# A change to a kernel

A Trainium2 kernel in raw Bass for eight cores. Each change is traced through the code before it is run; then its result is given, and at the end why.

## The inputs

From the reference program:

~~~python
D_MODEL = 2048
BATCH = 4
SEQ = 2048
DEPTH = 1
DEC_BATCH = 128
DEC_SEQ = 4
D_A = D_MODEL // 2
D_B = D_MODEL - D_A
DK = 128
H_A = D_A // DK
DV = D_A // H_A
CONV_W = 3
N_META = 16
CHUNK = 64
D_FF = -(-8 * D_MODEL // (3 * 256)) * 256
ALPHA = (2 * DEPTH) ** 0.25
BETA = (8 * DEPTH) ** -0.25
LN_EPS = 1e-5
RMS_EPS = 1e-6
N_IN = 2 * H_A * DK + 2 * H_A * DV + 3 * D_B
def setup_inputs(seed: int = 0) -> dict:
    key = jax.random.key(seed)
    ks = jax.random.split(key, 24)
    nrm = lambda i, shape: jax.random.normal(ks[i], shape, jnp.float32)
    col_scale = jnp.concatenate([
        jnp.ones((2 * H_A * DK,)),
        jnp.full((H_A * DV,), BETA),
        jnp.ones((H_A * DV + 2 * D_B,)),
        jnp.full((D_B,), BETA),
    ]).astype(jnp.float32)
    return {
        "x_prompt": nrm(0, (BATCH, SEQ, D_MODEL)),
        "x_sample": nrm(1, (DEC_BATCH, DEC_SEQ, D_MODEL)),
        "state_hgrn": 0.5 * nrm(2, (DEPTH, DEC_BATCH, H_A, DK, DV)),
        "state_conv": nrm(3, (DEPTH, DEC_BATCH, CONV_W - 1, D_B)),
        "meta_tokens": nrm(4, (N_META, D_MODEL)),
        "ln0_g": 1.0 + 0.02 * nrm(5, (D_MODEL,)),
        "ln0_b": 0.02 * nrm(6, (D_MODEL,)),
        "w_in": nrm(7, (DEPTH, D_MODEL, N_IN)) * D_MODEL ** -0.5 * col_scale,
        "b_f": 0.1 * nrm(8, (DEPTH, H_A * DK)),
        "lb_param": 0.1 * nrm(9, (DEPTH + 1, H_A * DK)),
        "gnorm_g": 1.0 + 0.02 * nrm(10, (DEPTH, H_A * DV)),
        "conv_w": nrm(11, (DEPTH, CONV_W, D_B)) * CONV_W ** -0.5,
        "w_o": nrm(12, (DEPTH, D_MODEL, D_MODEL)) * D_MODEL ** -0.5 * BETA,
        "ln1_g": 1.0 + 0.02 * nrm(13, (DEPTH, D_MODEL)),
        "ln1_b": 0.02 * nrm(14, (DEPTH, D_MODEL)),
        "w_gate": nrm(15, (DEPTH, D_MODEL, D_FF)) * D_MODEL ** -0.5,
        "w_up": nrm(16, (DEPTH, D_MODEL, D_FF)) * D_MODEL ** -0.5,
        "w_down": nrm(17, (DEPTH, D_FF, D_MODEL)) * D_FF ** -0.5 * BETA,
        "ln2_g": 1.0 + 0.02 * nrm(18, (DEPTH, D_MODEL)),
        "ln2_b": 0.02 * nrm(19, (DEPTH, D_MODEL)),
    }
~~~

## The kernel

This version passes the check below. Parts that the changes do not touch are left out, as marked.

~~~python
import os
import numpy as np
from contextlib import ExitStack
import concourse.bass as bass
import concourse.mybir as mybir
from concourse.bass_utils import run_bass_kernel_spmd
F32 = mybir.dt.float32
BF16 = mybir.dt.bfloat16
AF = mybir.ActivationFunctionType
ALU = mybir.AluOpType
D = 2048
KC = 16
NH = 8
DFF = 5632
NIN = 7168
ALPHA = 2.0 ** 0.25
LN_EPS = 1e-5
RMS_EPS = 1e-6
TO = 1090
OC = 2
SC = 1026
TP = 1040
NSLOT = 3
SLOTW = 4096
OWN_GROUPS = [(0, 512), (512, 1024), (1024, 1090)]
PRE_GROUPS = [(0, 512), (512, 1024), (1024, 1040)]
H_GROUPS = [(2, 365), (365, 728), (728, 1090)]
OWN_TILES = [(OC + 128 * j, 128) for j in range(8)] + [(SC, 64)]
# ... lines 29 to 52 left out
class Sig:
    def __init__(self, sem, keys, step=1):
        self.sem = sem
        self.at = {k: step * (i + 1) for i, k in enumerate(keys)}
    def part(self, first, n):
        p = Sig(self.sem, ())
        p.at = {i: self.at[first + i] for i in range(n)}
        return p
def ffn_steps():
    steps = [("gu", 0, 0), ("gu", 0, 1)]
    for g in range(1, NFG):
# ... lines 64 to 66 left out
        steps.append(("gu", g, 1))
    steps.append(("dn", NFG - 1, 0))
    return steps
# ... lines 70 to 79 stand in the diff
    units = []
    for u in range(4):
        units.append(("col", 256, "w_in", 1024 + 256 * u))
    for u in range(4):
        units.append(("col", 256, "w_in", 2048 + 256 * u))
    for H in range(2):
# ... lines 86 to 93 left out
        for j in range(4 * H, 4 * H + 4):
            units.append(("col", 128, "w_in", 5120 + 128 * j))
            units.append(("col", 128, "w_in", 6144 + 128 * j))
            units.append(("col", 128, "w_in", 4096 + 128 * j))
    for n in range(8):
# ... lines 99 to 106 stand in the diff
                    units.append(("row", 2048, "w_down", 512 * gg + 256 * v))
    return units
UNITS = weight_units()
U_V = 4
# ... lines 111 to 126 stand in the diff
def build_nc():
    nc = bass.Bass("TRN2", target_bir_lowering=False)
    def din(name, shape):
        return nc.dram_tensor(name, shape, F32, kind="ExternalInput").ap()
    def dout(name, shape):
        return nc.dram_tensor(name, shape, F32, kind="ExternalOutput").ap()
# ... lines 133 to 135 left out
    w_gate = din("w_gate", [D, DFF]); w_up = din("w_up", [D, DFF]); w_down = din("w_down", [DFF, D])
    ln0_g = din("ln0_g", [D]); ln0_b = din("ln0_b", [D]); ln1_g = din("ln1_g", [D]); ln1_b = din("ln1_b", [D])
# ... lines 138 to 143 left out
    mats = {"w_in": w_in, "w_o": w_o, "w_gate": w_gate, "w_up": w_up, "w_down": w_down}
    es = ExitStack()
    with es:
        def sb(name, shape, dt=F32):
            return es.enter_context(nc.sbuf_tensor(name, shape, dt))
        arA = sb("arA", [128, KC * TO], BF16)
        arB = sb("arB", [128, KC * TO], BF16)
        NC_W = 17564
        arC = sb("arC", [128, NC_W], F32)
# ... lines 153 to 155 left out
        Sf = sb("Sf", [128, NH, 128], F32)
        Sb = sb("Sb", [128, NH, 128], BF16)
        cst = sb("cst", [128, NCONST], F32)
        identb = sb("identb", [128, 128], BF16)
# ... lines 160 to 163 left out
        lp = sb("lp", [128, 2, NH], F32)
        C1o = sb("C1o", [128, NH, 8], F32); C2o = sb("C2o", [128, NH, 8], F32)
        C1p = sb("C1p", [128, NH, 9], F32); C2p = sb("C2p", [128, NH, 9], F32)
# ... lines 167 to 172 stand in the diff
        ps = es.enter_context(nc.psum_tensor("ps", [128, 8, 512], F32))
        psb = ps[:].bitcast(BF16)
        xnT_pre = arA[:, 0:KC * TP].rearrange("p (k t) -> p k t", k=KC)
        aT = arA[:].rearrange("p (k t) -> p k t", k=KC)
        xnT = arB[:].rearrange("p (k t) -> p k t", k=KC)
        hT = xnT
# ... lines 179 to 194 left out
        resid = [arC[:, 2048 * j:2048 * (j + 1)] for j in range(8)] + [rsamp[:]]
        Sin = [misc[:, 512 * i:512 * (i + 1)].rearrange("p (h v) -> p h v", h=4) for i in range(4)]
        Sjb = [misc[:, 2048 + 256 * i:2048 + 256 * (i + 1)].bitcast(BF16).rearrange("p (h v) -> p h v", h=4) for i in range(4)]
        lnA = misc[:, 0:2048]; lnB = misc[:, 2048:4096]
# ... lines 199 to 204 stand in the diff
        gsq = misc[:, 3584:4096]
        gon = misc[:, 4096:4608]
# ... lines 207 to 225 left out
        noml = cols[:, 56:64]
        g0c = cols[:, 64:80]; b0c = cols[:, 80:96]; g1c = cols[:, 96:112]; b1c = cols[:, 112:128]
# ... lines 228 to 237 stand in the diff
        def sem(name):
            return es.enter_context(nc.semaphore(name))
        def sig(name, keys, step=1):
            return Sig(sem(name), list(keys), step)
# ... lines 242 to 246 left out
        bar = sem("bar")
        ld_cst = sem("ld_cst"); ld_vec = sem("ld_vec"); ld_sc = sem("ld_sc")
        vec_t = sem("vec_t"); vec_c = sem("vec_c"); lb_d = sem("lb_d"); lb_a = sem("lb_a"); omlf_d = sem("omlf_d")
        cols_d = sem("cols_d"); masks = sem("masks"); sct_t = sem("sct_t"); sct_a = sem("sct_a"); sf0 = sem("sf0")
        ld_x = [sem("ld_x%d" % i) for i in range(4)]
# ... lines 252 to 258 stand in the diff
        pv_fm = sig("pv_fm", range(18)); pv_ev = sig("pv_ev", range(18))
        ps_t = sig("ps_t", range(9)); ps_ka = sig("ps_ka", range(9)); ps_kv = sig("ps_kv", range(9))
        ps_tm = sig("ps_tm", range(9)); ps_S = sig("ps_S", range(9))
# ... lines 262 to 275 left out
        a_rs = sig("a_rs", gla9); a_on = sig("a_on", gla9); a_out = sig("a_out", gla9)
        a_si = sig("a_si", range(2)); a_ks = sig("a_ks", range(2))
        st_sp = sem("st_sp")
# ... lines 279 to 291 stand in the diff
        ld_s3 = [sem("ld_s3%d" % i) for i in range(4)]; st_s3 = [sem("st_s3%d" % i) for i in range(4)]; st_y2 = [sem("st_y2%d" % i) for i in range(2)]
        u_km = sig("u_km", range(16)); u_kv = sig("u_kv", range(16)); u_de = sig("u_de", range(16)); u_S = sig("u_S", range(16))
        y_bn = ln_bn.part(NLN + 9, 9); y_mv = ln_mv.part(NLN + 9, 9); y_lg = ln_lg.part(NLN + 9, 9); y_rs = ln_rs.part(NLN + 9, 9)
        y_nb = ln_nb.part(NLN + 9, 9); y_xn = ln_xn.part(NLN + 9, 10); y_g = n_gs.part(9, 10); y_b = n_bs.part(9, 8)
        st_y = sem("st_y")
        unit_done = {}
# ... lines 298 to 300 left out
        for H in range(2):
            for i in range(4):
# ... lines 303 to 306 left out
                unit_done[U_H[H] + 14 + 3 * i] = (b_fm, 4 * H + i)
            for i in range(2):
# ... lines 309 to 315 stand in the diff
            ffn_unit[(kind, g, half)] = u
            if kind == "gu":
# ... lines 318 to 322 left out
            u += n
        def barrier(e, k):
# ... lines 325 to 331 stand in the diff
        def tensor_program(e):
            def fm(wv, cb, xT, groups, banks):
# ... lines 334 to 346 left out
            def ln_transposes(src, R, b0):
                ins = None
                for kb in range(KC):
                    ins = e.transpose(out=ps[:, b0 + kb // 4, (kb % 4) * 128:(kb % 4) * 128 + R],
                                      in_=src[:R, kb * 128:(kb + 1) * 128], identity=ident[:R, :R])
                return ins
            def ln0_T(t):
# ... lines 354 to 358 left out
                ln_transposes(xst[ln_slot(t)], LN_ROWS[t], ln_bank(t)).then_inc(ln_T.sem)
            e.wait_ge(ld_cst, 16)
            e.wait_ge(ld_vec, 128)
            e.transpose(out=ps[:, 1, 0:120], in_=vecs[0:120, :], identity=ident[:120, :120]).then_inc(vec_t)
# ... lines 363 to 372 left out
            for h in range(NH):
                u = h // 2
                w_wait(e, u)
                if h > 0:
                    e.wait_ge(pz_sg.sem, pz_sg.at[h - 1])
                fm(unit_view(u), 128 * (h % 2), xnT_pre, PRE_GROUPS, [0, 1, 2]).then_inc(pz_fm.sem)
# ... lines 379 to 383 left out
            for half in range(2):
                for ti, (c0, R) in enumerate(PRE_TILES):
                    n = 9 * half + ti
                    if ti == 0:
                        w_wait(e, U_V + 2 * half)
                        w_wait(e, U_V + 2 * half + 1)
                    if n >= 3:
                        e.wait_ge(pv_ev.sem, pv_ev.at[n - 3])
                    v_tile([unit_view(U_V + 2 * half), unit_view(U_V + 2 * half + 1)], xnT_pre, c0, R, n % 3).then_inc(pv_fm.sem)
# ... lines 393 to 489 left out
            for H in range(2):
                b = U_H[H]
                for i in range(4):
                    h = 4 * H + i
                    w_wait(e, b + 2 * i)
# ... lines 495 to 499 left out
                    fm(unit_view(b + 2 * i), 0, xnT, OWN_GROUPS, [0, 1, 2]).then_inc(z_fm.sem)
                    w_wait(e, b + 2 * i + 1)
                    if i > 0:
                        e.wait_ge(q_si.sem, q_si.at[(h - 1, 1)])
                    fm(unit_view(b + 2 * i + 1), 0, xnT, OWN_GROUPS, [3, 4, 5]).then_inc(q_fm.sem)
                w_wait(e, b + 8)
                w_wait(e, b + 9)
                for ti, (c0, R) in enumerate(OWN_TILES):
                    if ti >= 2:
                        e.wait_ge(v_ev.sem, v_ev.at[(H, ti - 2)])
                    v_tile([unit_view(b + 8), unit_view(b + 9)], xnT, c0, R, 6 + ti % 2).then_inc(v_fm.sem)
                for i in range(4):
                    h = 4 * H + i
                    if i % 2 == 0:
                        w_wait(e, b + 10 + i // 2)
# ... lines 515 to 520 left out
                    fm(unit_view(b + 10 + i // 2), 128 * (i % 2), xnT, OWN_GROUPS, [0, 1, 2] if i % 2 == 0 else [3, 4, 5]).then_inc(g_fm.sem)
# ... lines 522 to 524 left out
                for jj in range(4):
                    j = 4 * H + jj
                    w_wait(e, b + 12 + 3 * jj)
                    if jj > 0:
                        e.wait_ge(b_y.sem, b_y.at[j - 1])
                    fm(unit_view(b + 12 + 3 * jj), 0, xnT, OWN_GROUPS, [0, 1, 2]).then_inc(c_fm.sem)
                    gla_piece(H, 3 * jj + 1)
                    w_wait(e, b + 13 + 3 * jj)
                    e.wait_ge(c_ev.sem, c_ev.at[j])
                    fm(unit_view(b + 13 + 3 * jj), 0, xnT, OWN_GROUPS, [0, 1, 2]).then_inc(x_fm.sem)
                    gla_piece(H, 3 * jj + 2)
                    w_wait(e, b + 14 + 3 * jj)
                    e.wait_ge(x_u.sem, x_u.at[j])
                    fm(unit_view(b + 14 + 3 * jj), 0, xnT, OWN_GROUPS, [0, 1, 2]).then_inc(b_fm.sem)
# ... lines 539 to 544 left out
            e.wait_ge(a_out.sem, a_out.at[(1, 8)])
            for j in range(8):
# ... lines 547 to 571 stand in the diff
                    e.wait_ge(u_S.sem, u_S.at[j - 1])
                for h in range(NH):
                    ins = e.matmul(ps[:, 6 + h // 4, (h % 4) * 128:(h % 4 + 1) * 128], lhsT=km3[:64, h, :],
                                   rhs=vs_all[:64, h * 128:(h + 1) * 128], start=True, stop=True)
# ... lines 576 to 599 stand in the diff
                chunks = [(g - 1, kc) for kc in range(4)] if last else []
                chunks += [(g, kc) for kc in range(4)]
                for i in range(len(chunks) // 2):
                    w_wait(e, ud + i)
                e.wait_ge(f_ac.sem, f_ac.at[12 * g + 11])
                for x in range(36):
                    m = dn_first(g) + x
                    n, t = dn_tile(x, last)
                    c0, R = OWN_TILES[t]
                    if m == 74:
                        e.wait_ge(u_S.sem, u_S.at[15])
                    if m >= 4:
                        e.wait_ge(f_ad.sem, f_ad.at[m - 2 if m < 74 else m - 4])
                    elif m >= 2:
                        e.wait_ge(f_ad.sem, f_ad.at[m - 2])
                    for i, (gg, kc) in enumerate(chunks):
                        ins = e.matmul(ps[:R, dn_bank(m), :], lhsT=actT[gg % 2][:, kc, c0:c0 + R],
                                       rhs=unit_view(ud + i // 2)[:, i % 2, 512 * n:512 * (n + 1)],
# ... lines 618 to 624 left out
        def scalar_program(e):
            def act(out, in_, func, scale=1.0, bias=0.0):
                return e.activation(out=out, in_=in_, func=func, bias=bias, scale=scale)
            def rstd(sm, mv, R, mv_sig, lg_sig, rs_sig, t):
                e.wait_ge(mv_sig.sem, mv_sig.at[t])
                act(sm[:R, 2:3], mv[:R, 1:2], AF.Ln, bias=LN_EPS).then_inc(lg_sig.sem)
                e.wait_ge(lg_sig.sem, lg_sig.at[t])
                act(sm[:R, 0:1], sm[:R, 2:3], AF.Exp, scale=-0.5).then_inc(rs_sig.sem)
            def ln0_norm(t):
# ... lines 634 to 637 left out
                act(xt[:R], xt[:R], AF.Identity, scale=sm_[q][:R, 0:1], bias=sm_[q][:R, 1:2]).then_inc(ln_xn.sem)
            def ln_evac(dstT, pieces, b0, gc, bc):
                ins = None
                for kb in range(KC):
                    if (kb // 4) % 2 == 0:
                        for (r0, nr, c0) in pieces:
                            o = (kb % 4) * 128 + r0
                            ins = act(dstT[:, kb, c0:c0 + nr], ps[:, b0 + kb // 4, o:o + nr], AF.Identity,
                                      scale=gc[:, kb:kb + 1], bias=bc[:, kb:kb + 1])
                return ins
            def ln0_evac(t):
                e.wait_ge(ln_T.sem, ln_T.at[t])
                ln_evac(xnT_pre if t < 9 else xnT, ln_pieces(t), ln_bank(t), g0c, b0c).then_inc(ln_ea.sem)
# ... lines 651 to 662 left out
            act(scT.rearrange("p j s -> p (j s)"), ps[:, 0, 0:256], AF.Copy).then_inc(sct_a)
# ... lines 664 to 669 left out
            for h in range(NH):
# ... lines 671 to 681 left out
                act(tt[1][:, 16:TP], tt[0][:, 16:TP], AF.Ln, scale=nomlf[:, h:h + 1], bias=1.0).then_inc(pz_ln.sem)
# ... lines 683 to 762 left out
            def samp_copy(H, j):
                sl, n = j % 4, 16 * H + j
                e.wait_ge(ld_si[sl], 16 * (n // 4 + 1))
                if n >= 4:
                    e.wait_ge(si_o.sem, n - 3)
                act(Sjb[sl], Sin[sl], AF.Copy).then_inc(si_b.sem)
# ... lines 769 to 794 left out
            for H in range(2):
                for i in range(4):
                    head(H, i)
                for ti, (c0, R) in enumerate(OWN_TILES):
                    e.wait_ge(v_fm.sem, v_fm.at[(H, ti)])
                    act(v_tok[:R, ti, 0:512], ps[:R, 6 + ti % 2, 0:512], AF.Copy).then_inc(v_ev.sem)
# ... lines 801 to 808 left out
                for jj in range(4):
# ... lines 810 to 820 left out
                    act(ulast_s[:, j, :].rearrange("p (s t) -> p s t", t=2),
                        tt[2][:, 0:96].rearrange("p (s t) -> p s t", t=6)[:, :, 4:6], AF.Copy).then_inc(x_ul.sem)
                    gla_piece(H, 3 * jj + 3)
            e.wait_ge(f_t1, 1)
            act(cout2, ps[:2, 0:2, :].rearrange("p b c -> p (b c)"), AF.Copy).then_inc(f_c1)
            e.wait_ge(f_t2, 1)
            act(cout, ps[:32, 2:4, :].rearrange("p b c -> p (b c)"), AF.Copy).then_inc(f_c2)
            barrier(e, 2)
# ... lines 829 to 853 stand in the diff
                e.wait_ge(y_rs.sem, y_rs.at[t])
                act(sm_[q][:R, 1:2], sm_[q][:R, 3:4], AF.Copy, scale=sm_[q][:R, 0:1]).then_inc(y_nb.sem)
                e.wait_ge(y_nb.sem, y_nb.at[t])
                for a0, a1 in LN2_PARTS[t]:
                    act(resid[t][:R, a0:a1], resid[t][:R, a0:a1], AF.Identity,
                        scale=sm_[q][:R, 0:1], bias=sm_[q][:R, 1:2]).then_inc(y_xn.sem)
        def vector_program(e):
            def tensor(out, in0, in1, op):
                return e.tensor_tensor(out=out, in0=in0, in1=in1, op=op)
            def scalar(out, in0, s1, op0, s2=None, op1=None):
                if op1 is None:
                    return e.tensor_scalar(out=out, in0=in0, scalar1=s1, scalar2=None, op0=op0)
                return e.tensor_scalar(out=out, in0=in0, scalar1=s1, scalar2=s2, op0=op0, op1=op1)
            def fused(out, in0, s, in1, op0, op1):
                return e.scalar_tensor_tensor(out=out, in0=in0, scalar=s, in1=in1, op0=op0, op1=op1)
            def stats(src, R, q, t, bn_sig, mv_sig):
                for i in range(4):
                    ins = e.bn_stats(out=stt_[q][:R, i, :], in_=src[:R, i * 512:(i + 1) * 512])
                ins.then_inc(bn_sig.sem)
                e.wait_ge(bn_sig.sem, bn_sig.at[t])
                e.bn_aggr(out=mv_[q][:R, :], in_=stt_[q][:R].rearrange("p a b -> p (a b)")).then_inc(mv_sig.sem)
            def neg_mean(R, q, t, mv_sig, rs_sig, nb_sig):
                e.wait_ge(mv_sig.sem, mv_sig.at[t])
                e.wait_ge(rs_sig.sem, rs_sig.at[t])
                fused(sm_[q][:R, 1:2], mv_[q][:R, 0:1], -1.0, sm_[q][:R, 0:1], ALU.mult, ALU.mult).then_inc(nb_sig.sem)
            def ln0_stats(t):
                q, R = t % 4, LN_ROWS[t]
                e.wait_ge(ld_x[ln_slot(t)], 16 * (len(ln_prev_in_slot(t)) + 1))
                stats(xst[ln_slot(t)], R, q, t, ln_bn, ln_mv)
# ... lines 883 to 889 stand in the diff
                    if (kb // 4) % 2 == 1:
                        for (r0, nr, c0) in pieces:
                            o = (kb % 4) * 128 + r0
                            ins = scalar(dstT[:, kb, c0:c0 + nr], ps[:, b0 + kb // 4, o:o + nr], gc[:, kb:kb + 1], ALU.mult,
                                         s2=bc[:, kb:kb + 1], op1=ALU.add)
                return ins
            def ln0_evac(t):
                e.wait_ge(ln_T.sem, ln_T.at[t])
                ln_evac(xnT_pre if t < 9 else xnT, ln_pieces(t), ln_bank(t), g0c, b0c).then_inc(ln_ed.sem)
# ... lines 899 to 913 left out
            e.memset(Sf[:], 0.0).then_inc(sf0)
# ... lines 915 to 925 left out
            for h in range(NH):
# ... lines 927 to 932 left out
                e.tensor_tensor_scan(out=tt[2][:, 0:TP], data0=mask_pre[:, :], data1=tt[1][:, 0:TP],
                                     initial=0.0, op0=ALU.mult, op1=ALU.add).then_inc(pz_b.sem)
# ... lines 935 to 941 left out
                fused(ka_pre[:, h, 16:TP], tt[0][:, 16:TP], omlf[:, h:h + 1], tt[3][:, 16:TP], ALU.mult, ALU.mult).then_inc(pz_ka.sem)
# ... lines 943 to 1041 left out
            for H in range(2):
# ... lines 1043 to 1050 left out
                for jj in range(4):
# ... lines 1052 to 1070 left out
                    fused(cv[:, 0:1024], U[:, 1:1025], cw[:, j, 1:2], cv[:, 0:1024], ALU.mult, ALU.add).then_inc(x_t2.sem)
# ... lines 1072 to 1075 left out
                    fused(cvs, Us[:, :, 1:5], cw[:, j, 1:2], cvs, ALU.mult, ALU.add).then_inc(x_s1.sem)
                    e.wait_ge(x_s1.sem, x_s1.at[j])
                    fused(cvs, Us[:, :, 0:4], cw[:, j, 0:1], cvs, ALU.mult, ALU.add).then_inc(x_cv.sem)
# ... lines 1079 to 1081 left out
                    tensor(aT[:, 8 + j, OC + 510:OC + 1022], ps[:, 1, 0:512], cv[:, 510:1022], ALU.mult)
                    tensor(aT[:, 8 + j, OC + 1022:OC + 1024], ps[:, 2, 0:2], cv[:, 1022:1024], ALU.mult)
# ... lines 1084 to 1150 stand in the diff
                return e.bn_stats(out=stt_[t % 4][:R, n, :], in_=resid[t][:R, n * 512:(n + 1) * 512])
            def ln2_gain(t):
                R = OWN_TILES[t][1]
                for i, (a0, a1) in enumerate(LN2_PARTS[t]):
                    e.wait_ge(y_xn.sem, y_xn.at[t + i])
                    tensor(resid[t][:R, a0:a1], resid[t][:R, a0:a1], lnA[:R, a0:a1], ALU.mult).then_inc(y_g.sem)
            def down(g):
                if g > 0:
                    e.wait_ge(f_ad.sem, f_ad.at[dn_first(g) - 1])
# ... lines 1160 to 1162 left out
            def down_last():
                first = dn_first(NFG - 1)
                e.wait_ge(f_ad.sem, f_ad.at[first - 1])
                e.wait_ge(ld_A, 48)
                for t in range(9):
# ... lines 1168 to 1176 left out
                    e.bn_aggr(out=mv_[q][:R, :], in_=stt_[q][:R].rearrange("p a b -> p (a b)")).then_inc(y_ag.sem)
                    e.wait_ge(y_ag.sem, y_ag.at[t])
                    scalar(sm_[q][:R, 3:4], mv_[q][:R, 0:1], -1.0, ALU.mult).then_inc(y_mv.sem)
                ln2_gain(8)
                e.wait_ge(ld_B, 48)
                for i, (a0, a1) in enumerate(LN2_PARTS[8]):
                    e.wait_ge(y_g.sem, y_g.at[8 + i])
                    tensor(resid[8][:64, a0:a1], resid[8][:64, a0:a1], lnB[:64, a0:a1], ALU.add).then_inc(y_bl.sem)
# ... lines 1185 to 1190 left out
                    down_last()
        def gpsimd_program(e):
# ... lines 1193 to 1204 stand in the diff
            e.wait_ge(masks, 2)
            e.memset(mask_own[:, OC:OC + 1024].rearrange("p (c t) -> p c t", t=128)[:, :, 0:1], 0.0)
            e.memset(mask_own[:, SC:SC + 64].rearrange("p (c t) -> p c t", t=4)[:, :, 0:1], 0.0)
# ... lines 1208 to 1221 stand in the diff
                e.tensor_tensor(out=resid[t][:R], in0=resid[t][:R], in1=lnB[:R], op=ALU.add).then_inc(y_b.sem)
        def sync_program(e):
            for t in range(NLN):
                before = ln_prev_in_slot(t)
                if before:
                    e.wait_ge(ln_T.sem, ln_T.at[before[-1]])
                e.dma_start(out=xst[ln_slot(t)][:LN_ROWS[t]], in_=xsrc[t]).then_inc(ld_x[ln_slot(t)], 16)
            barrier(e, 1)
            for H in range(2):
                for j in range(16):
# ... lines 1232 to 1234 left out
                    if j == 4:
                        e.wait_ge(a_S.sem, a_S.at[(H, 7)])
                        e.dma_start(out=s_p[4 * H:4 * H + 4].rearrange("h k v -> k h v"), in_=Sf[:, 4 * H:4 * H + 4, :]).then_inc(st_sp, 16)
# ... lines 1238 to 1240 left out
            e.wait_ge(f_c2, 1)
            e.dma_start(out=c_s, in_=cout).then_inc(st_c, 16)
# ... lines 1243 to 1258 stand in the diff
                        e.wait_ge(st_s3[j % 4], 16 * (j // 4))
                    e.dma_start(out=Sin3[j % 4], in_=sh[j].rearrange("h k v -> k h v")).then_inc(ld_s3[j % 4], 16)
# ... lines 1261 to 1265 left out
            e.dma_start(out=lnA, in_=ln2_g.partition_broadcast(128)).then_inc(ld_A, 16)
            e.dma_start(out=lnB, in_=ln2_b.partition_broadcast(128)).then_inc(ld_B, 16)
            for t in range(8):
                e.wait_ge(y_b.sem, y_b.at[t])
                e.dma_start(out=ydst[t], in_=resid[t]).then_inc(st_y, 16)
            for i, (a0, a1) in enumerate(LN2_PARTS[8]):
                e.wait_ge(y_bl.sem, y_bl.at[i])
                e.dma_start(out=y_samp[:, a0:a1], in_=resid[8][:64, a0:a1]).then_inc(st_y2[i], 16)
# ... lines 1274 to 1341 left out
    R = res.results
# ... lines 1343 to 1358 left out
~~~

## The check

Each version is built for the chip and then run in the instruction-level simulator with its race detector on. The run must end, and the outputs must be finite and agree with the reference within bounds. A version can fail by a data race, a semaphore race, a deadlock, NaN or inf, wrong values, a read of memory that it has not written, or a refusal by the build. The simulator fills memory that was never written with NaN and refuses most reads of bytes that still belong to an earlier tile.

## Change 1, to the kernel above

~~~diff
--- before.py
+++ after.py
@@ -70,10 +70,16 @@
 FFN_STEPS = ffn_steps()
 LN2_PARTS = [[(0, 2048)]] * 8 + [[(0, 1024), (1024, 2048)]]
 N_DN = 36 * (NFG - 1)
+LN1_READY = {0: 2, 2: 5, 4: 8}
+SAMP_STEPS = [13 + 2 * j for j in range(16)]
 def dn_first(g):
     return 36 * g if g < NFG - 1 else 36 * (NFG - 2)
 def dn_tile(x, last):
     return (x % 4, x // 4) if last else (x // 9, x % 9)
+def wo_bank(m):
+    return m % 8 if m < 27 else m % 4
+def gu_block(x):
+    return x // 2, x % 2
 def dn_bank(m):
     return 4 + m % 2 if m < 72 else 4 + m % 4
 def weight_units():
@@ -99,8 +105,12 @@
         units.append(("col", 256, "w_o", 256 * n))
     for kind, g, u in FFN_STEPS:
         if kind == "gu":
-            units.append(("col", 256, "w_gate", 512 * g + 256 * u))
-            units.append(("col", 256, "w_up", 512 * g + 256 * u))
+            if g == 0 and u == 0:
+                units.append(("pair", 128, "", 0))
+                units.append(("pair", 128, "", 128))
+            else:
+                units.append(("col", 256, "w_gate", 512 * g + 256 * u))
+                units.append(("col", 256, "w_up", 512 * g + 256 * u))
         else:
             for gg in ([g] if g < NFG - 1 else [NFG - 2, NFG - 1]):
                 for v in range(2):
@@ -111,16 +121,22 @@
 U_H = [8, 32]
 U_WO = 56
 U_F = 64
-U_GROWN = 66
-GROWN_ORDER = [3, 4, 0, 1, 2]
+U_GROWN = 65
+WO_SLOTS = [2, 0, 1, 5, 6, 7, 2, 0]
+GROWN_ORDER = [3, 4, 2, 0, 1]
 def unit_slot(u):
-    return u % NSLOT if u < U_GROWN else GROWN_ORDER[(u - U_GROWN) % 5]
+    if u < U_WO:
+        return u % NSLOT
+    if u < U_F:
+        return WO_SLOTS[u - U_WO]
+    return 1 if u < U_GROWN else GROWN_ORDER[(u - U_GROWN) % 5]
 def unit_uses():
-    fills, last, out = {}, {}, []
+    value, last, out = {}, {}, []
     for u in range(len(UNITS)):
         s = unit_slot(u)
-        out.append((fills.get(s, 0), last.get(s)))
-        fills[s] = fills.get(s, 0) + 1
+        before = value.get(s, 0)
+        value[s] = before + (32 if UNITS[u][0] == "pair" else 16)
+        out.append((value[s], last.get(s)))
         last[s] = u
     return out
 UNIT_USES = unit_uses()
@@ -167,6 +183,7 @@
         C2s = sb("C2s", [128, NH, 16], F32)
         mvs = sb("mvs", [128, 9, 2], F32)
         stt_ = [sb("stt%d" % i, [128, 4, 6], F32) for i in range(4)]
+        stn = sb("stn", [128, 9, 4, 6], F32)
         mv_ = [sb("mv%d" % i, [128, 2], F32) for i in range(4)]
         sm_ = [sb("sm%d" % i, [128, 4], F32) for i in range(4)]
         ulast = sb("ulast", [128, 8, 2], F32)
@@ -199,6 +216,7 @@
         sgt = [misc[:, 4096:4608], misc[:, 4608:5120]]
         actT = [arA[:, 4 * TO * i:4 * TO * (i + 1)].rearrange("p (k t) -> p k t", k=4) for i in range(2)]
         Sin3 = [misc[:, 1024 * i:1024 * (i + 1)].rearrange("p (h v) -> p h v", h=NH) for i in range(4)]
+        hb = [arC[:, 16384:17408].bitcast(BF16), Sf[:].rearrange("p h v -> p (h v)").bitcast(BF16)]
         km3 = Sf[:].rearrange("p h v -> p (h v)")[:, 0:512].bitcast(BF16).rearrange("p (h k) -> p h k", h=NH)
         ks_all = mask_pre[:, 0:1024].rearrange("p (h k) -> p h k", h=NH)
         vecs = misc[:, 3584:3712]
@@ -228,10 +246,13 @@
         bfr = cols[:, 128:136]
         nomlf = cols[:, 136:144]
         slot_mem = [slots[:, i, :] for i in range(NSLOT)] + \
-                   [arA[:, 8 * TO + i * SLOTW:8 * TO + (i + 1) * SLOTW] for i in range(2)]
+                   [arA[:, 8 * TO + i * SLOTW:8 * TO + (i + 1) * SLOTW] for i in range(2)] + \
+                   [arB[:, i * SLOTW:(i + 1) * SLOTW] for i in range(3)]
         def unit_view(u):
             kind, width, _, _ = UNITS[u]
             flat = slot_mem[unit_slot(u)]
+            if kind == "pair":
+                return flat.rearrange("p (m k c) -> p m k c", m=2, k=KC)
             if kind == "col":
                 return flat[:, 0:KC * width].rearrange("p (k c) -> p k c", k=KC)
             return flat.rearrange("p (k c) -> p k c", k=2)
@@ -252,7 +273,7 @@
         ln_bn = sig("ln_bn", range(NLN + 18)); ln_mv = sig("ln_mv", range(NLN + 18)); ln_lg = sig("ln_lg", range(NLN + 18))
         ln_rs = sig("ln_rs", range(NLN + 18)); ln_nb = sig("ln_nb", range(NLN + 18)); ln_xn = sig("ln_xn", range(NLN + 19))
         ln_T = sig("ln_T", range(NLN)); ln_ea = sig("ln_ea", range(NLN)); ln_ed = sig("ln_ed", range(NLN))
-        w_ld = [sem("w_ld%d" % i) for i in range(5)]
+        w_ld = [sem("w_ld%d" % i) for i in range(8)]
         pz_fm = sig("pz_fm", heads); pz_sg = sig("pz_sg", heads); pz_ln = sig("pz_ln", heads)
         pz_b = sig("pz_b", heads); pz_d = sig("pz_d", heads); pz_e = sig("pz_e", heads)
         pz_ka = sig("pz_ka", heads); pz_c = sig("pz_c", heads)
@@ -279,13 +300,13 @@
         ld_si = [sem("ld_si%d" % i) for i in range(4)]
         si_b = sig("si_b", samp); si_o = sig("si_o", samp)
         f_t1 = sem("f_t1"); f_c1 = sem("f_c1"); f_t2 = sem("f_t2"); f_c2 = sem("f_c2"); st_c = sem("st_c")
-        ld_A = sem("ld_A"); ld_B = sem("ld_B"); ln_sc = sig("ln_sc", range(2))
+        ld_A = sem("ld_A"); ld_B = sem("ld_B"); ln_sc = sem("ln_sc")
         ld_r = [sem("ld_r%d" % i) for i in range(9)]
         r_n = sig("r_n", range(9)); r_g = sig("r_g", range(9)); r_b = sig("r_b", range(9))
-        wo_fm = sig("wo_fm", range(72)); wo_ad = sig("wo_ad", range(72))
+        wo_fm = sig("wo_fm", range(36)); wo_ad = sig("wo_ad", range(36))
         n_bn = ln_bn.part(NLN, 9); n_mv = ln_mv.part(NLN, 9); n_lg = ln_lg.part(NLN, 9); n_rs = ln_rs.part(NLN, 9)
         n_nb = ln_nb.part(NLN, 9); n_xn = ln_xn.part(NLN, 9); n_T = sig("n_T", range(9)); n_ea = sig("n_ea", range(9))
-        n_ed = sig("n_ed", range(9)); n_gs = sig("n_gs", range(19)); n_bs = sig("n_bs", range(17)); y_bl = sig("y_bl", range(2)); y_ag = sig("y_ag", range(9)); n_g = n_gs.part(0, 9); n_b = n_bs.part(0, 9)
+        n_bf = sig("n_bf", range(9)); n_gs = sig("n_gs", range(19)); n_bs = sig("n_bs", range(17)); y_bl = sig("y_bl", range(2)); ln_ag = sig("ln_ag", range(18)); n_ag = ln_ag.part(0, 9); y_ag = ln_ag.part(9, 9); n_g = n_gs.part(0, 9); n_b = n_bs.part(0, 9)
         gu = range(12 * NFG); dn = range(N_DN)
         f_gu = sig("f_gu", gu); f_sg = sig("f_sg", gu); f_ac = sig("f_ac", gu)
         f_dn = sig("f_dn", dn); f_ad = sig("f_ad", dn)
@@ -309,7 +330,7 @@
                 unit_done[U_H[H] + 8 + i] = (v_fm, (H, 8))
                 unit_done[U_H[H] + 10 + i] = (g_fm, 4 * H + 2 * i + 1)
         for n in range(8):
-            unit_done[U_WO + n] = (wo_fm, 9 * n + 8)
+            unit_done[U_WO + n] = (wo_fm, 9 * (n // 2) + 8)
         ffn_unit = {}
         u = U_F
         for kind, g, half in FFN_STEPS:
@@ -325,7 +346,7 @@
             e.drain().then_inc(bar, 1)
             e.wait_ge(bar, 4 * k)
         def w_wait(e, u):
-            e.wait_ge(w_ld[unit_slot(u)], 16 * (UNIT_USES[u][0] + 1))
+            e.wait_ge(w_ld[unit_slot(u)], UNIT_USES[u][0])
         xsrc = [xp[c0:c0 + R, :] for c0, R in PRE_TILES] + [xo[128 * j:128 * (j + 1), :] for j in range(8)] + [xs[:, :]]
         rsrc = [xo[128 * j:128 * (j + 1), :] for j in range(8)] + [xs[0:64, :]]
         ydst = [y_own[128 * j:128 * (j + 1), :] for j in range(8)] + [y_samp[:, :]]
@@ -547,25 +568,34 @@
                 ins = e.transpose(out=ps[:32, 2 + j // 4, (j % 4) * 128:(j % 4 + 1) * 128], in_=ulast_s[:, j, :], identity=ident)
             ins.then_inc(f_t2)
             barrier(e, 2)
-            for n in range(8):
-                w_wait(e, U_WO + n)
-                wv = unit_view(U_WO + n)
+            def ln1_T(t):
+                c0, R = OWN_TILES[t]
+                b0 = 4 + 2 * (t % 2)
+                e.wait_ge(n_b.sem, n_b.at[t])
+                if t >= 2:
+                    e.wait_ge(n_ea.sem, n_ea.at[t - 2])
+                for kb in range(KC):
+                    ins = e.transpose(out=psb[:, b0 + kb // 8, (kb % 8) * 128:(kb % 8) * 128 + R],
+                                      in_=hb[t % 2][:R, kb * 128:(kb + 1) * 128], identity=identb[:R, :R])
+                ins.then_inc(n_T.sem)
+            for n in range(4):
+                w_wait(e, U_WO + 2 * n)
+                w_wait(e, U_WO + 2 * n + 1)
                 for t, (c0, R) in enumerate(OWN_TILES):
                     m = 9 * n + t
-                    if m >= 4:
-                        e.wait_ge(wo_ad.sem, wo_ad.at[m - 4])
-                    for k in range(KC):
-                        ins = e.matmul(ps[:R, m % 4, 0:256], lhsT=aT[:, k, c0:c0 + R], rhs=wv[:, k, 0:256],
-                                       start=(k == 0), stop=(k == KC - 1))
+                    if m >= 27:
+                        e.wait_ge(wo_ad.sem, wo_ad.at[m - 4 if m >= 31 else 26])
+                    elif m >= 8:
+                        e.wait_ge(wo_ad.sem, wo_ad.at[m - 8])
+                    for u in range(2):
+                        wv = unit_view(U_WO + 2 * n + u)
+                        for k in range(KC):
+                            ins = e.matmul(ps[:R, wo_bank(m), 256 * u:256 * (u + 1)], lhsT=aT[:, k, c0:c0 + R], rhs=wv[:, k, :],
+                                           start=(k == 0), stop=(k == KC - 1))
                     ins.then_inc(wo_fm.sem)
-            e.wait_ge(wo_ad.sem, wo_ad.at[71])
-            for t, (c0, R) in enumerate(OWN_TILES):
-                e.wait_ge(n_xn.sem, n_xn.at[t])
-                if t >= 2:
-                    e.wait_ge(n_ea.sem, n_ea.at[t - 2])
-                    e.wait_ge(n_ed.sem, n_ed.at[t - 2])
-                ln_transposes(resid[t], R, 4 * (t % 2)).then_inc(n_T.sem)
-            barrier(e, 3)
+                    if n == 3 and t >= 4:
+                        ln1_T(t - 4)
+            e.wait_ge(wo_ad.sem, wo_ad.at[35])
             def samp_kv(j):
                 e.wait_ge(u_km.sem, u_km.at[j])
                 if j > 0:
@@ -576,24 +606,37 @@
                 ins.then_inc(u_kv.sem)
             def gate_up(g, u):
                 ug = ffn_unit[("gu", g, u)]
-                w_wait(e, ug)
-                w_wait(e, ug + 1)
-                gw, uw = unit_view(ug), unit_view(ug + 1)
-                for bb in range(2):
-                    for gi, (c0, c1) in enumerate(H_GROUPS):
-                        m = 12 * g + 6 * u + 3 * bb + gi
-                        gb = 2 * (m % 2)
-                        if m >= 2:
-                            e.wait_ge(f_ac.sem, f_ac.at[m - 2])
-                        for k in range(KC):
-                            e.matmul(ps[:, gb, 0:c1 - c0], lhsT=gw[:, k, 128 * bb:128 * (bb + 1)], rhs=hT[:, k, c0:c1],
-                                     start=(k == 0), stop=(k == KC - 1))
-                        for k in range(KC):
-                            ins = e.matmul(ps[:, gb + 1, 0:c1 - c0], lhsT=uw[:, k, 128 * bb:128 * (bb + 1)], rhs=hT[:, k, c0:c1],
-                                           start=(k == 0), stop=(k == KC - 1))
-                        ins.then_inc(f_gu.sem)
-                        if m % 2 == 0 and m < 32:
-                            samp_kv(m // 2)
+                pair = UNITS[ug][0] == "pair"
+                for x in range(6):
+                    gi, bb = gu_block(x)
+                    c0, c1 = H_GROUPS[gi]
+                    m = 12 * g + 6 * u + x
+                    gb = 2 * (m % 2)
+                    if pair:
+                        if x < 2:
+                            w_wait(e, ug + bb)
+                        gw, uw = unit_view(ug + bb)[:, 0], unit_view(ug + bb)[:, 1]
+                    else:
+                        if x == 0:
+                            w_wait(e, ug)
+                            w_wait(e, ug + 1)
+                        gw, uw = unit_view(ug)[:, :, 128 * bb:128 * (bb + 1)], unit_view(ug + 1)[:, :, 128 * bb:128 * (bb + 1)]
+                    if m in LN1_READY:
+                        e.wait_ge(n_ea.sem, n_ea.at[LN1_READY[m]])
+                    if m >= 2:
+                        e.wait_ge(f_ac.sem, f_ac.at[m - 2])
+                    for k in range(KC):
+                        e.matmul(ps[:, gb, 0:c1 - c0], lhsT=gw[:, k, :], rhs=hT[:, k, c0:c1],
+                                 start=(k == 0), stop=(k == KC - 1))
+                    for k in range(KC):
+                        ins = e.matmul(ps[:, gb + 1, 0:c1 - c0], lhsT=uw[:, k, :], rhs=hT[:, k, c0:c1],
+                                       start=(k == 0), stop=(k == KC - 1))
+                    ins.then_inc(f_gu.sem)
+                    if m < 2:
+                        ln1_T(5 + 2 * m)
+                        ln1_T(6 + 2 * m)
+                    if m in SAMP_STEPS:
+                        samp_kv(SAMP_STEPS.index(m))
             def down(g):
                 last = g == NFG - 1
                 ud = ffn_unit[("dn", g, 0)]
@@ -829,25 +872,35 @@
             for t, (c0, R) in enumerate(OWN_TILES):
                 e.wait_ge(ld_r[t], 16)
                 act(resid[t][:R], resid[t][:R], AF.Identity, scale=mvs[:R, t, 0:1], bias=mvs[:R, t, 1:2]).then_inc(r_n.sem)
-            for t in range(10):
-                if t < 9:
-                    q, R = t % 4, OWN_TILES[t][1]
-                    rstd(sm_[q], mv_[q], R, n_mv, n_lg, n_rs, t)
-                    e.wait_ge(n_nb.sem, n_nb.at[t])
-                    act(resid[t][:R], resid[t][:R], AF.Identity, scale=sm_[q][:R, 0:1], bias=sm_[q][:R, 1:2]).then_inc(n_xn.sem)
-                if t > 0:
-                    c0, R = OWN_TILES[t - 1]
-                    e.wait_ge(n_T.sem, n_T.at[t - 1])
-                    ln_evac(hT, [(0, R, c0)], 4 * ((t - 1) % 2), g1c, b1c).then_inc(n_ea.sem)
-            barrier(e, 3)
+            def ln1_evac(t):
+                c0, R = OWN_TILES[t]
+                b0 = 4 + 2 * (t % 2)
+                e.wait_ge(n_T.sem, n_T.at[t])
+                for i in range(2):
+                    ins = act(hT[:, 8 * i:8 * i + 8, c0:c0 + R],
+                              psb[:, b0 + i, :].rearrange("p (k t) -> p k t", t=128)[:, :, 0:R], AF.Copy)
+                ins.then_inc(n_ea.sem)
+            for t in range(9):
+                q, R = t % 4, OWN_TILES[t][1]
+                rstd(sm_[q], mv_[q], R, n_mv, n_lg, n_rs, t)
+                e.wait_ge(n_rs.sem, n_rs.at[t])
+                act(sm_[q][:R, 1:2], sm_[q][:R, 3:4], AF.Copy, scale=sm_[q][:R, 0:1]).then_inc(n_nb.sem)
+                e.wait_ge(n_nb.sem, n_nb.at[t])
+                act(resid[t][:R], resid[t][:R], AF.Identity, scale=sm_[q][:R, 0:1], bias=sm_[q][:R, 1:2]).then_inc(n_xn.sem)
+                if t >= 4:
+                    ln1_evac(t - 4)
             def silu_gate(m):
-                n = H_GROUPS[m % 3][1] - H_GROUPS[m % 3][0]
+                c0, c1 = H_GROUPS[gu_block(m % 6)[0]]
+                n = c1 - c0
                 e.wait_ge(f_gu.sem, f_gu.at[m])
                 if m >= 2:
                     e.wait_ge(f_ac.sem, f_ac.at[m - 2])
                 act(sgt[m % 2][:, 0:n], ps[:, 0 if m % 2 == 0 else 2, 0:n], AF.Silu).then_inc(f_sg.sem)
             for m in range(12 * NFG):
                 silu_gate(m)
+                if m < 2:
+                    ln1_evac(5 + 2 * m)
+                    ln1_evac(6 + 2 * m)
             for t in range(9):
                 q, R = t % 4, OWN_TILES[t][1]
                 rstd(sm_[q], mv_[q], R, y_mv, y_lg, y_rs, t)
@@ -883,7 +936,7 @@
                 neg_mean(R, q, t, ln_mv, ln_rs, ln_nb)
                 if t >= 9:
                     e.wait_ge(ln_nb.sem, ln_nb.at[t])
-                    e.tensor_copy(out=mvs[:R, t - 9, :], in_=sm_[q][:R, 0:2])
+                    scalar(mvs[:R, t - 9, :], sm_[q][:R, 0:2], ALPHA, ALU.mult)
             def ln_evac(dstT, pieces, b0, gc, bc):
                 ins = None
                 for kb in range(KC):
@@ -1084,67 +1137,86 @@
                     tensor(aT[:, 8 + j, SC:SC + 64], ps[:, 2, 2:66], cv[:, 1024:1088], ALU.mult).then_inc(b_y.sem)
                     gla_piece(H, 3 * jj + 3)
             barrier(e, 2)
-            def scale_ln(k):
-                e.wait_ge(ld_A, 16 * (k + 1))
-                scalar(lnA, lnA, ALPHA, ALU.mult)
-                e.wait_ge(ld_B, 16 * (k + 1))
-                scalar(lnB, lnB, ALPHA, ALU.mult).then_inc(ln_sc.sem)
-            scale_ln(0)
-            e.wait_ge(ln_sc.sem, ln_sc.at[0])
+            def wo_add(m):
+                n, t = m // 9, m % 9
+                R = OWN_TILES[t][1]
+                rs = resid[t][:R, 512 * n:512 * (n + 1)]
+                e.wait_ge(wo_fm.sem, wo_fm.at[m])
+                if n == 0:
+                    e.wait_ge(r_b.sem, r_b.at[t])
+                tensor(rs, rs, ps[:R, wo_bank(m), :], ALU.add).then_inc(wo_ad.sem)
+            def wo_stats(m):
+                n, t = m // 9, m % 9
+                R = OWN_TILES[t][1]
+                e.wait_ge(wo_ad.sem, wo_ad.at[m])
+                return e.bn_stats(out=stn[:R, t, n, :], in_=resid[t][:R, 512 * n:512 * (n + 1)])
+            def ln1_gain(t):
+                R = OWN_TILES[t][1]
+                e.wait_ge(n_xn.sem, n_xn.at[t])
+                tensor(resid[t][:R], resid[t][:R], lnA[:R], ALU.mult).then_inc(n_g.sem)
+            e.wait_ge(ld_B, 16)
+            scalar(lnB, lnB, ALPHA, ALU.mult).then_inc(ln_sc)
+            e.wait_ge(ld_A, 16)
             for t, (c0, R) in enumerate(OWN_TILES):
                 rt = resid[t]
                 e.wait_ge(r_n.sem, r_n.at[t])
                 tensor(rt[:R], rt[:R], lnA[:R], ALU.mult).then_inc(r_g.sem)
-                e.wait_ge(r_g.sem, r_g.at[t])
-                tensor(rt[:R], rt[:R], lnB[:R], ALU.add).then_inc(r_b.sem)
-            scale_ln(1)
-            e.wait_ge(r_b.sem, r_b.at[8])
-            for m in range(72):
-                n, t = m // 9, m % 9
-                R = OWN_TILES[t][1]
-                rs = resid[t][:R, 256 * n:256 * (n + 1)]
-                e.wait_ge(wo_fm.sem, wo_fm.at[m])
-                tensor(rs, rs, ps[:R, m % 4, 0:256], ALU.add).then_inc(wo_ad.sem)
-            e.wait_ge(ln_sc.sem, ln_sc.at[1])
-            for t in range(10):
-                if t < 9:
-                    q, R = t % 4, OWN_TILES[t][1]
-                    e.wait_ge(wo_ad.sem, wo_ad.at[63 + t])
-                    stats(resid[t], R, q, t, n_bn, n_mv)
-                    neg_mean(R, q, t, n_mv, n_rs, n_nb)
+                if t >= 3:
+                    wo_add(t - 3)
+            for m in range(6, 27):
+                wo_add(m)
+                wo_stats(m - 6)
+            for m in range(21, 27):
+                wo_stats(m)
+            e.wait_ge(ld_A, 32)
+            for t, (c0, R) in enumerate(OWN_TILES):
+                q = t % 4
+                wo_add(27 + t)
+                wo_stats(27 + t).then_inc(n_bn.sem)
                 if t > 0:
-                    c0, R = OWN_TILES[t - 1]
-                    rt = resid[t - 1]
-                    e.wait_ge(n_T.sem, n_T.at[t - 1])
-                    ln_evac(hT, [(0, R, c0)], 4 * ((t - 1) % 2), g1c, b1c).then_inc(n_ed.sem)
-                    tensor(rt[:R], rt[:R], lnA[:R], ALU.mult).then_inc(n_g.sem)
-            barrier(e, 3)
-            def samp_state(j):
+                    ln1_gain(t - 1)
+                e.wait_ge(n_bn.sem, n_bn.at[t])
+                e.bn_aggr(out=mv_[q][:R, :], in_=stn[:R, t].rearrange("p a b -> p (a b)")).then_inc(n_ag.sem)
+                e.wait_ge(n_ag.sem, n_ag.at[t])
+                scalar(sm_[q][:R, 3:4], mv_[q][:R, 0:1], -1.0, ALU.mult).then_inc(n_mv.sem)
+            ln1_gain(8)
+            def samp_scale(j):
                 sl = j % 4
                 if j > 0:
                     e.wait_ge(u_kv.sem, u_kv.at[j - 1])
                 scalar(km3[:64], ks_all[:64, :, :], sel[:64, j:j + 1], ALU.mult).then_inc(u_km.sem)
                 e.wait_ge(ld_s3[sl], 16 * (j // 4 + 1))
                 tensor(Sin3[sl], Sin3[sl], C2s[:, :, j:j + 1].broadcast_to([128, NH, 128]), ALU.mult).then_inc(u_de.sem)
+            def samp_add(j):
+                sl = j % 4
                 e.wait_ge(u_kv.sem, u_kv.at[j])
                 e.wait_ge(u_de.sem, u_de.at[j])
                 tensor(Sin3[sl], Sin3[sl], ps[:, 6:8, :].rearrange("p b (h v) -> p (b h) v", v=128), ALU.add).then_inc(u_S.sem)
             def gate_up(g, u):
-                for x in range(6 * u, 6 * u + 6):
-                    m = 12 * g + x
-                    c0, c1 = H_GROUPS[m % 3]
+                for x in range(6):
+                    gi, bb = gu_block(x)
+                    c0, c1 = H_GROUPS[gi]
+                    m = 12 * g + 6 * u + x
                     e.wait_ge(f_sg.sem, f_sg.at[m])
-                    if x == 0 and g >= 2:
+                    if x == 0 and u == 0 and g >= 2:
                         e.wait_ge(f_dn.sem, f_dn.at[dn_first(g - 2) + 35])
-                    tensor(actT[g % 2][:, x // 3, c0:c1], sgt[m % 2][:, 0:c1 - c0], ps[:, 2 * (m % 2) + 1, 0:c1 - c0],
+                    tensor(actT[g % 2][:, 2 * u + bb, c0:c1], sgt[m % 2][:, 0:c1 - c0], ps[:, 2 * (m % 2) + 1, 0:c1 - c0],
                            ALU.mult).then_inc(f_ac.sem)
-                    if m % 2 == 0 and m < 32:
-                        samp_state(m // 2)
+                    if m + 1 in SAMP_STEPS:
+                        if m + 1 == SAMP_STEPS[0]:
+                            e.wait_ge(n_T.sem, n_T.at[8])
+                        samp_scale(SAMP_STEPS.index(m + 1))
+                    if m in SAMP_STEPS:
+                        samp_add(SAMP_STEPS.index(m))
             def add_down(m, n, t):
                 R = OWN_TILES[t][1]
                 rs = resid[t][:R, 512 * n:512 * (n + 1)]
                 e.wait_ge(f_dn.sem, f_dn.at[m])
-                tensor(rs, rs, ps[:R, dn_bank(m), :], ALU.add).then_inc(f_ad.sem)
+                if m < 36:
+                    e.wait_ge(n_bf.sem, n_bf.at[t])
+                    fused(rs, rs, ALPHA, ps[:R, dn_bank(m), :], ALU.mult, ALU.add).then_inc(f_ad.sem)
+                else:
+                    tensor(rs, rs, ps[:R, dn_bank(m), :], ALU.add).then_inc(f_ad.sem)
             def ln2_stats(m, n, t):
                 R = OWN_TILES[t][1]
                 e.wait_ge(f_ad.sem, f_ad.at[m])
@@ -1193,12 +1265,26 @@
             def load_units(a, b):
                 for u in range(a, b):
                     kind, width, name, o = UNITS[u]
-                    fills, last = UNIT_USES[u]
+                    last = UNIT_USES[u][1]
                     if last is not None:
                         done, key = unit_done[last]
                         e.wait_ge(done.sem, done.at[key])
+                    if kind == "pair":
+                        for i, name in enumerate(("w_gate", "w_up")):
+                            e.dma_start(out=unit_view(u)[:, i], in_=mats[name][:, o:o + width].rearrange("(k p) c -> p k c", p=128)
+                                        ).then_inc(w_ld[unit_slot(u)], 16)
+                        continue
                     src = mats[name][:, o:o + width] if kind == "col" else mats[name][o:o + 256, :]
                     e.dma_start(out=unit_view(u), in_=src.rearrange("(k p) c -> p k c", p=128)).then_inc(w_ld[unit_slot(u)], 16)
+            def ln1_bias(t):
+                R = OWN_TILES[t][1]
+                e.wait_ge(n_g.sem, n_g.at[t])
+                if t >= 2:
+                    e.wait_ge(n_T.sem, n_T.at[t - 2])
+                e.tensor_tensor(out=hb[t % 2][:R], in0=resid[t][:R], in1=lnB[:R], op=ALU.add).then_inc(n_b.sem)
+            def ln1_resid(t):
+                R = OWN_TILES[t][1]
+                e.tensor_tensor(out=resid[t][:R], in0=resid[t][:R], in1=lnB[:R], op=ALU.add).then_inc(n_bf.sem)
             load_units(0, NSLOT)
             e.memset(mask_own[:], 1.0).then_inc(masks)
             e.memset(mask_pre[:], 1.0).then_inc(masks)
@@ -1208,14 +1294,31 @@
             e.memset(mask_own[:, 0:1], 0.0).then_inc(masks)
             e.memset(mask_pre[:, 16:TP].rearrange("p (c t) -> p c t", t=128)[:, :, 0:1], 0.0)
             e.memset(mask_pre[:, 0:1], 0.0).then_inc(masks)
-            load_units(NSLOT, U_GROWN)
+            load_units(NSLOT, U_WO + 3)
+            e.wait_ge(bar, 8)
+            load_units(U_WO + 3, U_WO + 6)
+            e.wait_ge(ln_sc, 1)
             for t, (c0, R) in enumerate(OWN_TILES):
-                e.wait_ge(n_g.sem, n_g.at[t])
-                if t == 0:
-                    e.wait_ge(ln_sc.sem, ln_sc.at[1])
-                e.tensor_tensor(out=resid[t][:R], in0=resid[t][:R], in1=lnB[:R], op=ALU.add).then_inc(n_b.sem)
-            e.wait_ge(bar, 12)
-            load_units(U_GROWN, len(UNITS))
+                e.wait_ge(r_g.sem, r_g.at[t])
+                e.tensor_tensor(out=resid[t][:R], in0=resid[t][:R], in1=lnB[:R], op=ALU.add).then_inc(r_b.sem)
+            load_units(U_WO + 6, U_GROWN)
+            e.wait_ge(ld_B, 32)
+            for t in range(5):
+                ln1_bias(t)
+            e.wait_ge(wo_fm.sem, wo_fm.at[35])
+            load_units(U_GROWN, U_GROWN + 2)
+            for t in range(5, 9):
+                ln1_bias(t)
+            load_units(U_GROWN + 2, U_GROWN + 4)
+            for t in range(3):
+                ln1_resid(t)
+            load_units(U_GROWN + 4, U_GROWN + 6)
+            for t in range(3, 6):
+                ln1_resid(t)
+            load_units(U_GROWN + 6, U_GROWN + 7)
+            for t in range(6, 9):
+                ln1_resid(t)
+            load_units(U_GROWN + 7, len(UNITS))
             e.wait_ge(ld_B, 48)
             for t, (c0, R) in enumerate(OWN_TILES[:8]):
                 e.wait_ge(y_g.sem, y_g.at[t])
@@ -1243,16 +1346,17 @@
             e.wait_ge(st_c, 32)
             e.wait_ge(st_sp, 32)
             barrier(e, 2)
-            e.dma_start(out=lnA, in_=ln0_g.partition_broadcast(128)).then_inc(ld_A, 16)
-            e.dma_start(out=lnB, in_=ln0_b.partition_broadcast(128)).then_inc(ld_B, 16)
             for t, (c0, R) in enumerate(OWN_TILES):
                 e.dma_start(out=resid[t][:R], in_=rsrc[t]).then_inc(ld_r[t], 16)
+                if t == 0:
+                    e.dma_start(out=lnA, in_=ln0_g.partition_broadcast(128)).then_inc(ld_A, 16)
+                    e.dma_start(out=lnB, in_=ln0_b.partition_broadcast(128)).then_inc(ld_B, 16)
+            e.wait_ge(r_g.sem, r_g.at[8])
+            e.dma_start(out=lnA, in_=ln1_g.partition_broadcast(128)).then_inc(ld_A, 16)
             e.wait_ge(r_b.sem, r_b.at[8])
-            e.dma_start(out=lnA, in_=ln1_g.partition_broadcast(128)).then_inc(ld_A, 16)
             e.dma_start(out=lnB, in_=ln1_b.partition_broadcast(128)).then_inc(ld_B, 16)
             e.wait_ge(n_g.sem, n_g.at[8])
-            e.wait_ge(n_b.sem, n_b.at[8])
-            barrier(e, 3)
+            e.wait_ge(n_bf.sem, n_bf.at[8])
             for j in range(18):
                 if j < 16:
                     if j >= 4:
~~~

### Trace

1. The hunks, in order.
   - Constants: `LN1_READY`, `SAMP_STEPS = [13 + 2 * j ...]`, `wo_bank` and `gu_block` are added. `dn_bank` is unchanged.
   - Units: the first gate/up units become "pair" units, each holding gate and up for 128 columns.
   - Slots: w_o gets `WO_SLOTS`, with slots 5–7 in arB. `UNIT_USES` now holds semaphore values.
   - Buffers: `stn` is added. `hb` lies on arC 16384:17408 and on Sf. `w_ld` grows to 8.
   - Signals: `wo_fm`/`wo_ad` shrink to 36. `n_bf`, `ln_ag` and `n_ag` are new, and `n_ed` goes.
   - PE: w_o uses 512-wide tiles, `ln1_T` gives bf16 transposes into banks 4–7, and barrier 3 goes. Gate/up is reordered and `samp_kv` moves to `SAMP_STEPS`.
   - ACT: `ln1_evac`, and the -mean*rstd product moves here.
   - DVE: ALPHA folded into `mvs`, lnB and the first down add; sample work is split into `samp_scale` and `samp_add`.
   - Pool: the LN biases and paced weight loads. SP: load order and the `n_bf` wait.

2. Slots. Units 56–58 take slots 2, 0, 1; 59–61 take 5, 6, 7; 62 and 63 take 2 and 0; 64 takes 1; 65 onward takes 3, 4, 2, 0, 1. Unit 62 waits for unit 56 through `wo_fm` 8, and unit 64 waits for unit 58 through key 9*1+8 = 17. The arB slots are filled after `e.wait_ge(bar, 8)`, when all four engines have drained from reading xnT. Slots 3 and 4 overwrite aT only after `e.wait_ge(wo_fm.sem, wo_fm.at[35])`.

3. Pair units. 2*16*128 = 4096 elements fill one slot. Two DMAs add 32, and `value[s] = before + 32` makes the wait need both. Unit 65 is awaited at x=1 through `w_wait(e, ug + bb)`. The columns match `128 * bb`.

4. Could hT be written over w_o weights still in use? Slots 5–7 feed n=1 and n=2 (59; 60 and 61). `ln1_evac(0)` waits `n_T` 0, whose transposes come after m=31 on PE. The Trainium skill's page on TensorE says matmuls complete in program order, so those reads have ended.

5. w_o PSUM. Two 256-column groups share a bank, one after the other. The second start clears only has_written bits, not data, per the PSUM page, and the first group is already complete. For m in 8..26 the wait is m-8, which frees m%8. At m=27 the wait is key 26, emptying all banks; from m=31 it is m-4. Banks 4–7 are then free for `ln1_T`: 8 blocks of 128 bf16 make 1024, exactly one bank.

6. Does LN1 stall? T0 follows m=31 and needs `n_g` 0, issued by DVE after `wo_add(28)`. T2 needs `n_ea` 0, which ACT gives at t=4 after `wo_add(31)`. T4 needs `n_ea` 2, at t=6 after `wo_add(33)`, already multiplied. Bias 4 needs `n_T` 2. T5 and T6 follow gate m=0, T7 and T8 follow m=1; ACT runs silu 0, evac 5 and 6, silu 1, evac 7 and 8. The chain moves.

7. hT coverage. Gate group 0 ends at 365 and tile 2 ends at 386; group 1 ends at 728 and tile 5 at 770; group 2 needs tile 8. `LN1_READY` asks for 2, 5 and 8.

8. Scale and reuse. The residual is ALPHA*(x*rstd - mean*rstd)*g + ALPHA*b, as wanted. LN1's residual gains ALPHA once, in `fused` for m<36, after `n_bf` for that tile. sm_ and mv_ reuse at t and t-4 is closed by `ln1_gain(t - 1)` waiting `n_xn` 3 steps later. hb[1] and km3 share Sf; `e.wait_ge(n_T.sem, n_T.at[8])` precedes the first km3 write. hb[0] ends at 17408, below 17564. `stn` is only 864 bytes; no SBUF total can be formed from the printed lines.

9. Sin3 lies on lnA/lnB. SP waits `n_g` 8 and `n_bf` 8 before the state loads. Pool's last `ln1_resid` follows unit 71, whose slot 4 frees with unit 66. That unit belongs to gu(0,1), ending at m=11, before the first sample step at 13.

10. Sample work against the down banks. Before, sample j ran at gate m = 2j, so j=15 ran at m=30, in gu(2,1). Now `SAMP_STEPS[15]` = 43 = 12*3 + 7, which is gu(3,1), x=1. `samp_kv` uses banks 6 and 7. `dn_bank` still enters them at down tile 74, behind the unchanged `if m == 74: e.wait_ge(u_S.sem, u_S.at[15])`. Tiles 72–107 are dn(2).

11. Where does dn(2) stand on PE? DVE at the start of gate g=4 waits `f_dn.at[dn_first(2) + 35]`, and PE at m=50 waits for `f_ac` 48. So dn(2) must precede gu(4,0). Three lines of `ffn_steps` are left out. In each iteration they stand before `steps.append(("gu", g, 1))`. dn(2) is therefore either in iteration 3, before gu(3,1), or at the very head of iteration 4. The second would leave no reason for the split into halves. The older constants also point to the first: with sample 15 at m=30, dn(1) in iteration 2 precedes gu(2,1) and must keep to banks 4 and 5, which is what `m < 72` says. The placement remains an inference.

12. Followed through with dn(2) in iteration 3: PE finishes gu(3,0), m=36..41, having served samples 0–14 (m up to 41). It starts dn(2), issues tiles 72 and 73, and at 74 waits for 16 `u_S`. Sample 15's `samp_kv` sits after gate m=43, later in PE's own stream. DVE's `samp_add(15)` waits on `u_kv` 15, also from that point. `u_S` stays at 15 and PE never moves.

13. Weighing. The LN1 pipeline, slots, banks and scales all close. The wait at tile 74 depends on an instruction behind it in the same queue if dn(2) precedes gu(3,1), which the constants favour. That stall would come on every schedule. The forecast is a deadlock, with doubt left by the unprinted step order.

Verdict before the run: it deadlocks (chance of passing: 24 in 100).

### Result

The version deadlocked.

~~~text
DeadlockException: Deadlock detected!
simulate(): machine quiescent with 5 timeline(s) still parked — deadlock:
  Core 0: PE waits for DVE, DVE waits for PE.
  Core 0: PE is stuck at I-8638 (EventSemaphore, just before kernel.py:659): u_S (Sem252) is 15 and must be >= 16. DVE I-16879 (TensorTensor, kernel.py:915) would add 1, but comes 78 instructions after I-16801, where DVE is stuck.
  Core 0: DVE is stuck at I-16801 (EventSemaphore, just before kernel.py:915): f_dn (Sem237) is 74 and must be >= 75. PE I-8643 (Matmult, kernel.py:659) would add 1, but comes 5 instructions after I-8638, where PE is stuck; 285 more instructions would add to it.
  Core 0: PL is stuck at I-17942 (EventSemaphore, just before kernel.py:1278): f_dn (Sem237) is 74 and must be >= 108. PE I-8643 (Matmult, kernel.py:659) would add 1, but comes 5 instructions after I-8638, where PE is stuck; 285 more instructions would add to it.
  Core 0: ACT is stuck at I-14662 (EventSemaphore, just before kernel.py:670): f_gu (Sem234) is 42 and must be >= 43. PE I-8843 (Matmult, kernel.py:632) would add 1, but comes 205 instructions after I-8638, where PE is stuck; 89 more instructions would add to it.
  Core 0: SP is stuck at I-18228 (EventSemaphore, just before kernel.py:1367): u_S (Sem252) is 15 and must be >= 16. DVE I-16879 (TensorTensor, kernel.py:915) would add 1, but comes 78 instructions after I-16801, where DVE is stuck.
~~~

## Trying a fix

Step 12 of the trace found it: PE I-8638 is the `u_S` wait at `m == 74`, at 15 of 16, because `SAMP_STEPS[15]` is 43, behind dn(2). DVE's `f_dn` wait (74 of 75) closes the ring. The last step must be at most 41; `11 + 2 * j` keeps the spacing.

~~~diff
--- before.py
+++ after.py
@@ -72,5 +72,5 @@
 N_DN = 36 * (NFG - 1)
 LN1_READY = {0: 2, 2: 5, 4: 8}
-SAMP_STEPS = [13 + 2 * j for j in range(16)]
+SAMP_STEPS = [11 + 2 * j for j in range(16)]
 def dn_first(g):
     return 36 * g if g < NFG - 1 else 36 * (NFG - 2)
~~~

Sample 15 now ends at m=41, the last gate of gu(3,0), ahead of tile 74. Sample 0's state load may need `n_bf` 8, hence likely `f_gu` 11; PE needs only `f_ac` 9 for that, and DVE posts it before `samp_scale(0)` at m=10. Banks 6 and 7 are free after `n_ea` 8 at m=4. The main risk is a second fault in the later phases, which the deadlock kept from running. Chance of passing: 82 in 100.

The patched version passed the check.

The pass confirms that sample 15 now comes before the wait at tile 74 and that the earlier start closes no new ring of waits in the simulator; the patched version was not run on a chip. The fault is cured with no added wait. It gives up slack: step 9's margin before the first sample step is gone, and that part of the forecast rests on left-out lines. Raising `dn_bank`'s 72 and the 74s together to a later down group would be another repair.

## Why change 1 failed

The rule comes from the code: a wait cannot be met by work behind it in the same queue, nor by another engine's increment that needs such work. Here DVE posts the sixteenth `u_S`, but only after `samp_kv(15)`, which stands behind the wait in PE's queue. In the kernel before the change the same guard stood in PE's queue, but the last sample ran at m=30, in gu(2,1), ahead of dn(2), so the guard was always reachable. A chip would hang too, since the Trainium skill names unsatisfiable semaphore waits as a cause of hangs.

The trace in hindsight. The forecast was right, and by the real cause: steps 10 and 12 decided it, and both hold.

Step 11 rested on the three left-out lines of `ffn_steps` and was marked there as an inference. The result settles it: dn(2) precedes gu(3,1). PE reached tile 74 with 42 gate steps done, so the run also got through the LN1 chain of step 6 without a deadlock. The values in step 8 were not run to an output in the failing version; the patched version ran to its outputs and they agreed with the reference within the bounds.

To carry over. When a change moves work to later steps of an in-order queue, recount where its last piece lands against every wait in that queue that needs the piece, directly or through another engine. An unchanged wait with a fixed index, such as the one at `m == 74`, is easily missed.
